# Layer-1 scale modulation moved from the TensorE stream to the VectorE stream, with a two-conditioning accumulator routine and retuned pump plans

A Trainium2 kernel in Tile, reviewed for correctness before it was run.

## The reference

~~~python
import jax, jax.numpy as jnp
from jax import lax
import numpy as np
D_MODEL = 2048
BATCH = 1
SEQ = 256
DEPTH = 4
GRID_W = 64
CTX_LEN = 256
N_MIXERS = 3
D_BRANCH = D_MODEL
NORM_EPS = 1e-6
FOURIER_GROUPS = 8
HEAD_DIM = 64
N_HEADS = D_BRANCH // HEAD_DIM
N_KV_HEADS = 4
GQA_GROUP = N_HEADS // N_KV_HEADS
WINDOW = 128
BLOCK = 128
BAND = 3 * BLOCK
ROPE_BASE = 10000.0
ATTN_SCALE = HEAD_DIM ** -0.5
NEG_INF = -1e30
ATTN_IN = (N_HEADS + 2 * N_KV_HEADS) * HEAD_DIM + D_BRANCH
CONV_WIDTH = 31
N_FOURIER_LAYERS = (DEPTH + 2) // 3
N_ATTN_LAYERS = (DEPTH + 1) // 3
N_CONV_LAYERS = DEPTH // 3
kernel_name = 'hybrid_fourier_window_conformer_dit'
def rms_norm(x, g):
    xf = x.astype(jnp.float32)
    y = xf * lax.rsqrt(jnp.mean(xf * xf, axis=-1, keepdims=True) + NORM_EPS)
    return (y * g.astype(jnp.float32)).astype(x.dtype)
def layer_norm(x, g, b):
    xf = x.astype(jnp.float32)
    mu = jnp.mean(xf, axis=-1, keepdims=True)
    var = jnp.mean(jnp.square(xf - mu), axis=-1, keepdims=True)
    y = (xf - mu) * lax.rsqrt(var + NORM_EPS) * g.astype(jnp.float32) + b.astype(jnp.float32)
    return y.astype(x.dtype)
def ada_modulation(cond, w, b):
    m = jax.nn.silu(cond) @ w + b
    return jnp.split(m, 3, axis=-1)
def axial_rope_tables(n_tokens):
    rows = n_tokens // GRID_W
    row = jnp.repeat(jnp.arange(rows), GRID_W).astype(jnp.float32)
    col = jnp.tile(jnp.arange(GRID_W), rows).astype(jnp.float32)
    quarter = HEAD_DIM // 4
    inv_freq = ROPE_BASE ** (-jnp.arange(quarter, dtype=jnp.float32) / quarter)
    ang_r = row[:, None] * inv_freq[None, :]
    ang_c = col[:, None] * inv_freq[None, :]
    ang = jnp.concatenate([ang_r, ang_r, ang_c, ang_c], axis=-1)
    return jnp.cos(ang), jnp.sin(ang)
def apply_rope(x, cos, sin):
    n = x.shape[1]
    bshape = (1, n) + (1,) * (x.ndim - 3) + (HEAD_DIM,)
    xf = x.astype(jnp.float32)
    xr = xf.reshape(x.shape[:-1] + (2, 2, HEAD_DIM // 4))
    rot = jnp.stack([-xr[..., 1, :], xr[..., 0, :]], axis=-2).reshape(x.shape)
    return (xf * cos.reshape(bshape) + rot * sin.reshape(bshape)).astype(x.dtype)
def fourier_mix(h, w_in, w_out):
    b, n, _ = h.shape
    u, z = jnp.split(h @ w_in, 2, axis=-1)
    ug = u.reshape(b, n, FOURIER_GROUPS, D_BRANCH // FOURIER_GROUPS).astype(jnp.float32)
    mixed = jnp.fft.fft2(ug, axes=(1, 3), norm='ortho').real
    y = mixed.reshape(b, n, D_BRANCH).astype(h.dtype) * jax.nn.silu(z)
    return y @ w_out
def conformer_conv_mix(h, w_in, dw_w, dw_b, ln_g, ln_b, w_out):
    a, a_gate, z = jnp.split(h @ w_in, 3, axis=-1)
    g = a * jax.nn.sigmoid(a_gate)
    pad = CONV_WIDTH // 2
    y = lax.conv_general_dilated(
        g, dw_w[:, None, :].astype(g.dtype), window_strides=(1,),
        padding=[(pad, pad)], dimension_numbers=('NWC', 'WIO', 'NWC'),
        feature_group_count=D_BRANCH) + dw_b
    y = jax.nn.silu(layer_norm(y, ln_g, ln_b))
    return (y * jax.nn.silu(z)) @ w_out
def split_qkvz(h, w_in):
    b, n, _ = h.shape
    proj = h @ w_in
    q_end = N_HEADS * HEAD_DIM
    k_end = q_end + N_KV_HEADS * HEAD_DIM
    v_end = k_end + N_KV_HEADS * HEAD_DIM
    q = proj[..., :q_end].reshape(b, n, N_KV_HEADS, GQA_GROUP, HEAD_DIM)
    k = proj[..., q_end:k_end].reshape(b, n, N_KV_HEADS, HEAD_DIM)
    v = proj[..., k_end:v_end].reshape(b, n, N_KV_HEADS, HEAD_DIM)
    z = proj[..., v_end:]
    return q, k, v, z
def sink_softmax(s, sink):
    s_sink = jnp.broadcast_to(sink[None, :, :, None, None], s.shape[:-1] + (1,))
    p = jax.nn.softmax(jnp.concatenate([s, s_sink], axis=-1), axis=-1)
    return p[..., :-1]
def window_attention_mix(h, hc, w_in, sink, w_out, cos, sin, with_ctx_out):
    b, n, _ = h.shape
    n_ctx = hc.shape[1]
    n_blocks = n // BLOCK
    q, k, v, z = split_qkvz(h, w_in)
    qc, kc, vc, zc = split_qkvz(hc, w_in)
    q = apply_rope(q, cos, sin) * ATTN_SCALE
    k = apply_rope(k, cos, sin)
    sink = sink.reshape(N_KV_HEADS, GQA_GROUP).astype(jnp.float32)
    pad = ((0, 0), (BLOCK, BLOCK), (0, 0), (0, 0))
    kp = jnp.pad(k, pad)
    vp = jnp.pad(v, pad)
    q_off = jnp.arange(BLOCK)[:, None]
    k_off = jnp.arange(BAND)[None, :] - BLOCK
    rel_ok = jnp.abs(q_off - k_off) <= WINDOW
    def block(bi):
        start = bi * BLOCK
        qb = lax.dynamic_slice_in_dim(q, start, BLOCK, axis=1)
        kb = lax.dynamic_slice_in_dim(kp, start, BAND, axis=1)
        vb = lax.dynamic_slice_in_dim(vp, start, BAND, axis=1)
        kpos = start + k_off
        valid = rel_ok & (kpos >= 0) & (kpos < n)
        s_loc = jnp.einsum('bqhgd,bkhd->bhgqk', qb, kb).astype(jnp.float32)
        s_loc = jnp.where(valid, s_loc, NEG_INF)
        s_ctx = jnp.einsum('bqhgd,bkhd->bhgqk', qb, kc).astype(jnp.float32)
        p = sink_softmax(jnp.concatenate([s_loc, s_ctx], axis=-1), sink).astype(v.dtype)
        return (jnp.einsum('bhgqk,bkhd->bqhgd', p[..., :BAND], vb)
                + jnp.einsum('bhgqk,bkhd->bqhgd', p[..., BAND:], vc))
    o = lax.map(block, jnp.arange(n_blocks))
    o = jnp.moveaxis(o, 0, 1).reshape(b, n, D_BRANCH)
    out = (o * jax.nn.silu(z)) @ w_out
    if not with_ctx_out:
        return out, None
    s_c = jnp.einsum('bqhgd,bkhd->bhgqk', qc * ATTN_SCALE, kc).astype(jnp.float32)
    p_c = sink_softmax(s_c, sink).astype(vc.dtype)
    oc = jnp.einsum('bhgqk,bkhd->bqhgd', p_c, vc).reshape(b, n_ctx, D_BRANCH)
    out_c = (oc * jax.nn.silu(zc)) @ w_out
    return out, out_c
def setup_inputs(seed: int = 0) -> dict:
    key = jax.random.key(seed)
    ks = jax.random.split(key, 20)
    f32 = jnp.float32
    def nrm(k, shape, s):
        return jax.random.normal(k, shape, f32) * s
    d, e = D_MODEL, D_BRANCH
    return {
        'x': nrm(ks[0], (BATCH, SEQ, d), 1.0),
        'c': nrm(ks[1], (BATCH, d), 1.0),
        'ctx': nrm(ks[2], (BATCH, CTX_LEN, d), 1.0),
        'c_ctx': nrm(ks[3], (d,), 1.0),
        'norm_g': 1.0 + nrm(ks[4], (DEPTH, d), 0.05),
        'ada_w': nrm(ks[5], (DEPTH, d, 3 * d), 0.5 * d ** -0.5),
        'ada_b': nrm(ks[6], (DEPTH, 3 * d), 0.02),
        'four_w_in': nrm(ks[7], (N_FOURIER_LAYERS, d, 2 * e), d ** -0.5),
        'four_w_out': nrm(ks[8], (N_FOURIER_LAYERS, e, d), e ** -0.5),
        'attn_w_in': nrm(ks[9], (N_ATTN_LAYERS, d, ATTN_IN), d ** -0.5),
        'attn_sink': nrm(ks[10], (N_ATTN_LAYERS, N_HEADS), 0.5),
        'attn_w_out': nrm(ks[11], (N_ATTN_LAYERS, e, d), e ** -0.5),
        'conv_w_in': nrm(ks[12], (N_CONV_LAYERS, d, 3 * e), d ** -0.5),
        'conv_dw_w': nrm(ks[13], (N_CONV_LAYERS, CONV_WIDTH, e), CONV_WIDTH ** -0.5),
        'conv_dw_b': nrm(ks[14], (N_CONV_LAYERS, e), 0.02),
        'conv_ln_g': 1.0 + nrm(ks[15], (N_CONV_LAYERS, e), 0.05),
        'conv_ln_b': nrm(ks[16], (N_CONV_LAYERS, e), 0.02),
        'conv_w_out': nrm(ks[17], (N_CONV_LAYERS, e, d), e ** -0.5),
        'final_g': 1.0 + nrm(ks[18], (d,), 0.05),
    }
def reference(x, c, ctx, c_ctx, norm_g, ada_w, ada_b, four_w_in, four_w_out,
              attn_w_in, attn_sink, attn_w_out, conv_w_in, conv_dw_w, conv_dw_b,
              conv_ln_g, conv_ln_b, conv_w_out, final_g):
    n_tokens = x.shape[1]
    cos, sin = axial_rope_tables(n_tokens)
    for i in range(DEPTH):
        kind, j = i % N_MIXERS, i // N_MIXERS
        with_ctx = i < DEPTH - 1
        shift, scale, gate = ada_modulation(c, ada_w[i], ada_b[i])
        h = rms_norm(x, norm_g[i]) * (1.0 + scale[:, None, :]) + shift[:, None, :]
        shift_c, scale_c, gate_c = ada_modulation(c_ctx, ada_w[i], ada_b[i])
        hc = rms_norm(ctx, norm_g[i]) * (1.0 + scale_c) + shift_c
        if kind == 0:
            o = fourier_mix(h, four_w_in[j], four_w_out[j])
            oc = fourier_mix(hc, four_w_in[j], four_w_out[j]) if with_ctx else None
        elif kind == 1:
            o, oc = window_attention_mix(h, hc, attn_w_in[j], attn_sink[j], attn_w_out[j],
                                         cos, sin, with_ctx)
        else:
            conv_args = (conv_w_in[j], conv_dw_w[j], conv_dw_b[j], conv_ln_g[j],
                         conv_ln_b[j], conv_w_out[j])
            o = conformer_conv_mix(h, *conv_args)
            oc = conformer_conv_mix(hc, *conv_args) if with_ctx else None
        x = x + gate[:, None, :] * o
        if with_ctx:
            ctx = ctx + gate_c * oc
    return rms_norm(x, final_g)
_drawn_inputs = setup_inputs
def setup_inputs(seed=0):
    import zlib
    import numpy as np
    out = dict(_drawn_inputs(seed))
    spreads = {}
    factors = {'ctx': 4.026,
     'norm_g': 3.09,
     'ada_b': 2.86,
     'attn_sink': 64.0,
     'conv_dw_b': 8.0,
     'conv_ln_g': 7.604,
     'conv_ln_b': 25.312}
    for name, (base, spread) in spreads.items():
        noise = np.random.default_rng([zlib.crc32(name.encode()), seed]).standard_normal(out[name].shape)
        drawn = base * np.exp(spread * noise) if base else spread * noise
        out[name] = __import__('jax').numpy.asarray(drawn.astype(out[name].dtype))
    for name, factor in factors.items():
        out[name] = (out[name] * factor).astype(out[name].dtype)
    return out
~~~

## The kernel before

This version passed the check below.

Parts that the change does not touch are left out, as marked.

~~~python
import math
from contextlib import ExitStack
import numpy as np
import concourse.bass as bass
import concourse.tile as tile
from concourse import mybir
from concourse.masks import make_identity
from concourse._compat import with_exitstack
F32 = mybir.dt.float32
F32R = mybir.dt.float32r
BF16 = mybir.dt.bfloat16
AF = mybir.ActivationFunctionType
ALU = mybir.AluOpType
AX = mybir.AxisListType
PSUM = bass.MemoryType.PSUM
P = 128
D = 2048
KT = D // P
EPS = 1e-6
TAPS = 31
PAD = TAPS // 2
SPLIT_PRIO = 300
A0U = 7.5
T0U = 6.5
T0O = 9
T1 = 14.25
T1O = 17.5
T2 = 20.25
T2Z = 21
T2O = 21
SA = 22
SV = 26
SV1 = 28
SV2 = 26
LASTK = 1
WI = 5
OWN = 1
BS = 3
BS3 = 0
JZ = 8
A0Z = 2
PB1 = 0
PB1O = 0
PB2 = 0
CSP = 15
LSP = 0
MSP = 0
T0A = 1
LNW = 4
EV3 = 2
RP = 300
RP2 = 0
FH = 300
FJ = 3
FK = 0
NS1 = 2
TZ = 3
PB3 = 4
AWB = 4
RB = 4
TB = 3
CH = 300
HPK = 6
@with_exitstack
def dit_kernel(ctx: ExitStack, tc: tile.TileContext, x, c, ctxt, c_ctx, norm_g, ada_w, ada_b,
               four_w_in, four_w_out, attn_w_in, attn_sink, attn_w_out, conv_w_in, conv_dw_w,
               conv_dw_b, conv_ln_g, conv_ln_b, conv_w_out, final_g, dft, rope, maskc, out):
    nc = tc.nc
    mm = nc.tensor.matmul
    cp = ctx.enter_context(tc.tile_pool(name="cp", bufs=1))
    wp = ctx.enter_context(tc.tile_pool(name="wp", bufs=1))
    ps_rs = ctx.enter_context(tc.tile_pool(name="ps_rs", bufs=1, space=PSUM))
    def rs_bank(n="rsb"):
        return ps_rs.tile([P, 512], F32, tag="rs", name=nm(n))
    def pool(st, name, space=None):
        kw = {} if space is None else {"space": space}
        return st.enter_context(tc.tile_pool(name=name, bufs=1, reuse_waits="tile", **kw))
# ... lines 78 to 81 left out
    def tmp(shape=(P, 512), dt=F32):
        return wp.tile(list(shape), dt, tag="tmp", bufs=TB, name=nm("tmp"))
    ident = cp.tile([P, P], F32, name="ident")
    make_identity(nc, ident)
    ones = cp.tile([P, P], F32, name="ones")
    nc.vector.memset(ones[:], 1.0)
    eps_t = cp.tile([P, 1], F32, name="eps_t")
    nc.vector.memset(eps_t[:], EPS)
    sel = cp.tile([P, 2], F32, name="sel")
    for o in range(2):
        nc.vector.tensor_reduce(sel[:, o:o + 1], ident[:, o:o + 97:32], axis=AX.X, op=ALU.add)
    sel8 = cp.tile([P, 8], F32, name="sel8")
    nc.vector.tensor_copy(sel8[:].rearrange("p (g o) -> p g o", g=4),
                          ident[:].rearrange("p (g r) -> p g r", g=4)[:, :, 0:2])
    one0 = cp.tile([P, 32], F32, name="one0")
    nc.gpsimd.memset(one0[:], 0.0)
    nc.gpsimd.memset(one0[:, 0:1], 1.0)
    csil = cp.tile([P, KT, 2], F32, name="csil")
    csil0 = cp.tile([P, 4, 32], F32, name="csil0")
    nc.gpsimd.memset(csil0[:], 0.0)
    adabT = cp.tile([P, 192], F32, name="adabT")
    ngT = cp.tile([P, 64], F32, name="ngT")
    colT = cp.tile([P, 64], F32, name="colT")
    modc = [cp.tile([P, 48, 2 if l < 2 else 1], F32, name=f"modc{l}") for l in range(4)]
    def rows_T(dst, srcs, q=nc.scalar):
        n = sum(s.shape[0] for s in srcs)
        t = tmp((P, P))
        o = 0
        for s in srcs:
            q.dma_start(t[o:o + s.shape[0], :], s)
            o += s.shape[0]
        pt = rs_bank("rt")
        nc.tensor.transpose(pt[:, :n], t[:n, :], ident[:n, :n])
        if dst is not None:
            nc.vector.tensor_copy(dst, pt[:, :n])
        return pt
    def w_rows(w, k0, c0, n=2):
        return w[k0 * P:(k0 + n) * P, c0:c0 + 512].rearrange("(k p) c -> p k c", p=P)
    def w_pairs(w, g, c0):
        return w[g * 256:(g + 1) * 256, c0:c0 + 512].rearrange("(p e) c -> p e c", e=2)
    wbox = [None, None, 0, None, 0]
    every = [0, 0]
    def w_piece(src, deint=False, lo_eng=None, n=2, prio=SPLIT_PRIO):
# ... lines 125 to 129 left out
        raw = pl.tile([P, 2, 512], F32, tag="raw", bufs=nb, name=nm("raw"))
        if isinstance(src, list):
            for b, v in enumerate(src):
                nc.sync.dma_start(raw[:, :, b * 256:(b + 1) * 256], v)
        else:
            nc.sync.dma_start(raw[:, 0:n, :], src)
        pl, nb = wbox[0], 2
        if wbox[1] is not None:
# ... lines 138 to 140 left out
        hi = pl.tile([P, 2, 512], F32R, tag="whi", bufs=nb, name=nm("whi"))
        lo = pl.tile([P, 2, 512], F32R, tag="wlo", bufs=nb, name=nm("wlo"))
# ... lines 143 to 190 left out
    def ada_tiles(k, n, j, pl, pa):
        w = 2 * P * n
        for q in range(4):
            if j == 0 and q > 1:
                aw = wp.tile([P, D // 2], F32, tag="aw", bufs=AWB, name=nm("aw"))[:].rearrange("p (k c) -> p k c", k=4)
            else:
                aw = pl.tile([P, 4, 512], F32, tag="aw", bufs=2, name=nm("aw"))
            for i in range(2):
                c0 = (1 - i) * D + P * k
                nc.sync.dma_start(aw[:, :, i * P * n:(i + 1) * P * n],
                                  ada_w[0, q * 512:(q + 1) * 512, c0:c0 + P * n].rearrange("(k p) c -> p k c", p=P))
            for g in range(4):
                cs = csil[:, 4 * q + g, :] if q else csil0[:, g, :]
                mm(pa[32 * g:32 * g + cs.shape[-1], :w], cs, aw[:, g, :w],
                   start=q == 0, stop=q == 3, skip_group_check=True)
            if q < 3:
                yield
        with tc.high_priority(offset=FH if j < FJ else 0):
            a = tmp()
            nc.scalar.copy(a[:, :w], pa[:, :w])
            for i in range(2 * n):
                mm(pa[:, 2 * i:2 * i + 2], a[:, i * P:(i + 1) * P], sel[:], start=True, stop=True)
            for i, c0 in enumerate((16 + k, k)):
                dst = modc[0][:, c0:c0 + n, :]
                nc.vector.tensor_add(dst, pa[:, 2 * n * i:2 * n * (i + 1)].rearrange("p (k o) -> p k o", o=2),
                                     adabT[:, c0:c0 + n].unsqueeze(2).to_broadcast([P, n, 2]))
                if i == 0:
                    nc.vector.scalar_tensor_tensor(dst, dst, 1.0, ngT[:, k:k + n].unsqueeze(2).to_broadcast([P, n, 2]),
                                                   op0=ALU.add, op1=ALU.mult)
        yield
    def ada_group(l, s, st):
        pa = acc = None
        for kt in range(KT):
            aw = st.get(l, s, kt)
            if st.pe:
                fp = pa is None
                if fp:
                    pa = psa_box[0].tile([P, 512], F32, tag="ada", name=nm("pa"))
                cs = csil[:, kt, :]
                if fp and kt < 4:
                    cs = csil0[:, kt, :]
                elif fp:
                    cs = wp.tile([P, 32], F32, name="cpad")[:]
                    nc.vector.memset(cs, 0.0)
                    nc.vector.tensor_copy(cs[:, 0:2], csil[:, kt, :])
                for g in range(4):
                    mm(pa[32 * g:32 * g + cs.shape[-1], :], cs, aw[g // 2][:, 512 * (g % 2):512 * (g % 2) + 512],
                       start=fp, stop=kt == KT - 1, skip_group_check=True)
            else:
                cc = csil[:, kt, 0:1]
                fd = acc is None
                if fd:
                    acc = cp.tile([P, D], F32, tag="adacc", name=nm("adacc"))
                w = D // 2
                for i in range(2):
                    cs = slice(w * i, w * i + w)
                    if fd:
                        ins = nc.vector.tensor_scalar(acc[:, cs], aw[i][:], cc, None, op0=ALU.mult)
                    else:
                        ins = nc.vector.scalar_tensor_tensor(acc[:, cs], aw[i][:], cc, acc[:, cs],
                                                             op0=ALU.mult, op1=ALU.add)
                    if ada_v.behind is not None:
                        tc.add_manual_dep(ins.ins, ada_v.behind.ins.name,
                                          mybir.DependencyInfo(mybir.DependencyClass.NoSync, mybir.DependencyReason.DATA),
                                          reason="the start of a layer goes first")
                        ada_v.behind = None
            yield
        no = 2 if acc is None else 1
        if acc is not None:
            fp = pa is None
            if fp:
                pa = rs_bank("pa")
            for g in range(4):
                mm(pa[32 * g:32 * g + 32, :], one0[:], acc[:, 512 * g:512 * g + 512],
                   start=fp, stop=True, skip_group_check=True)
        a = tmp()
        nc.scalar.copy(a[:], pa[:])
        for j in range(4):
            mm(pa[:, 8 * j:8 * j + 8], a[:, j * P:(j + 1) * P], sel8[:], start=True, stop=True, skip_group_check=True)
        no = min(no, 2 if l < 2 else 1)
        dst = modc[l][:, 16 * s:16 * s + 16, 0:no]
        c0 = 48 * l + 16 * s
        for o in range(no):
            dv = modc[l][:, 16 * s:16 * s + 16, o].rearrange("p (g j) -> p g j", g=4)
            nc.vector.tensor_add(dv, pa[:, :32].rearrange("p (j g o) -> p g j o", g=4, o=2)[:, :, :, o],
                                 adabT[:, c0:c0 + 16].rearrange("p (g j) -> p g j", g=4))
        if s == 1:
            g = ngT[:, 16 * l:16 * l + 16].unsqueeze(2).to_broadcast([P, 16, no])
            nc.vector.scalar_tensor_tensor(dst, dst, 1.0, g, op0=ALU.add, op1=ALU.mult)
        yield
    psa_box = [None]
    class Stream:
        def __init__(self, pe, todo):
            self.todo, self.done, self.credit, self.pe = todo, 0, 0.0, pe
            self.open, self.it = False, self.run()
            self.behind = None
        def get(self, l, s, kt):
            aw = []
            for h in range(2):
                t = wp.tile([P, D // 2], F32, tag="aw", bufs=AWB, name=nm("aw"))
                c0 = s * D + h * (D // 2)
                nc.sync.dma_start(t[:], ada_w[l, kt * P:(kt + 1) * P, c0:c0 + D // 2])
                aw.append(t)
            return aw
        def run(self):
            for l, s in self.todo:
                yield from ada_group(l, s, self)
        def pump(self, k):
            self.credit += k
            while self.credit >= 1 and self.done < KT * len(self.todo):
                self.credit -= 1
                self.close()
                next(self.it)
                self.done += 1
                self.open = self.done % KT == 0
        def close(self):
            if self.open:
                next(self.it)
                self.open = False
        def plan(self, quarters, steps):
            self.rate = max(0.0, (4 * quarters - self.done) / steps)
            self.goal = 4 * quarters
        def step(self):
            if self.done < self.goal:
                self.pump(self.rate)
            elif self.open:
                self.close()
        def until(self, l, s):
            need = KT * (self.todo.index((l, s)) + 1)
            self.credit = 0.0
            self.pump(max(0, need - self.done))
            if self.done == need:
                self.close()
    ada_a = Stream(True, [(0, 2), (1, 0), (1, 1)])
    ada_v = Stream(False, [(1, 2)] + [(l, s) for l in (2, 3) for s in range(3)])
    def shift(l, kt, o):
        return modc[l][:, kt, o:o + 1]
    def scale(l, kt, o):
        return modc[l][:, 16 + kt, o:o + 1]
    def gate(l, kt, o):
        return modc[l][:, 32 + kt, o:o + 1]
    def rstd_bc(sc, tag="ss", first=None):
        r = wp.tile([P, 4], F32, tag="rcol", bufs=2, name=nm("rcol"))
        nc.scalar.activation(r[:, :2], sc, AF.Sqrt, bias=eps_t[:], scale=1.0 / D)
        nc.vector.reciprocal(r[:, :2], r[:, :2])
        dg = tmp()
        nc.vector.tensor_scalar(dg[:, :P], ident[:], r[:, 0:1], None, op0=ALU.mult)
        nc.scalar.mul(dg[:, P:2 * P], ident[:], r[:, 1:2])
        pt = rs_bank("prs")
        mm(pt[:, :256], ones[:], dg[:, :256], start=True, stop=True)
        if first:
            first(pt[:, :256])
        rs = cp.tile([P, 256], F32, tag=tag, name=nm("rstd"))
        nc.scalar.copy(rs[:], pt[:, :256])
        return rs
    class Stats:
        def __init__(self, tag="ss", eng=None):
            self.k, self.tag, self.eng = 0, tag, eng or nc.vector
            self.ss = cp.tile([P, 256], F32, tag=tag, name=nm("ss"))
            self.last = []
        def add(self, src):
            dst = self.ss if self.k == 0 else tmp()
            nc.scalar.square(dst[:, :256], src)
            if self.k >= KT - LASTK:
                self.last.append(dst)
            elif self.k:
                self.eng.tensor_add(self.ss[:], self.ss[:], dst[:, :256])
            self.k += 1
            if self.k == KT - LASTK:
                self.pt = rs_bank("pss")
                self.col(self.ss)
            elif self.k > KT - LASTK:
                self.col(dst)
        def col(self, t):
            for m in range(2):
                mm(self.pt[:, m:m + 1], t[:, m * P:(m + 1) * P], ones[:, 0:1],
                   start=self.k == KT - LASTK and m == 0, stop=self.k == KT, skip_group_check=True)
        def cols(self):
            return self.pt
        def rstd(self, first=None):
            return rstd_bc(self.cols()[:, 0:2], self.tag, first)
    def sqrt_table(s):
        t = wp.tile([P, 4], F32, tag="rcol", bufs=2, name=nm("warm"))
        nc.scalar.activation(t[:, 0:1], s, AF.Sqrt)
    built = [None]
    def build_h(xt, rs, l, kt, o, hh, hl):
        t = tmp()
        n = xt.shape[-1]
        nc.vector.scalar_tensor_tensor(t[:, :n], xt, scale(l, kt, o), rs, op0=ALU.mult, op1=ALU.mult)
        nc.scalar.activation(hh, t[:, :n], AF.Identity, bias=shift(l, kt, o), scale=1.0)
        built[0] = nc.vector.scalar_tensor_tensor(hl, t[:, :n], shift(l, kt, o), hh.bitcast(F32),
                                                  op0=ALU.add, op1=ALU.subtract)
    hx = [None] * KT
    def new_hx(kt):
        hx[kt] = hxp.tile([P, 2, 256], F32R, tag=f"hx{kt}", name=nm("hx"))
        return hx[kt][:, 0, :], hx[kt][:, 1, :]
    def boundary(st, l, hold=False):
        def build(kt, rs):
            build_h(xT[kt][:], rs, l, kt, 0, *new_hx(kt))
# ... lines 390 to 392 left out
        with tc.high_priority(offset=CH):
            rs = st.rstd(first)
            for kt in range(2, HPK):
                build(kt, rs[:])
        ada_v.behind = built[0]
        if hold:
            yield
        for kt in range(HPK, KT):
            build(kt, rs[:])
    def split(hh, hl, src):
        nc.scalar.copy(hh, src)
        nc.vector.tensor_sub(hl, src, hh.bitcast(F32))
    xT = [cp.tile([P, 256], F32, name=f"xT{k}") for k in range(KT)]
    def load_dft(pl):
        raw = tmp()
        raw2 = tmp()
        hi = pl.tile([P, 896], F32R, name=nm("dfth"))
        lo = pl.tile([P, 896], F32R, name=nm("dftl"))
# ... lines 411 to 414 left out
    def fourier_u(accs, tabs, wk, psd, ys, w, dtag):
# ... lines 416 to 418 left out
        u2 = [wk.tile([P, 512], F32, tag=f"u{m}", name=nm("u")) for m in range(len(accs) - 2)]
        for t, b in zip(u2, accs[2:]):
            nc.scalar.copy(t[:], b[:])
        for s in range(w // 256):
            if s:
                us = split_r(u2)
            bs = [psd.tile([P, 512], F32, tag=dtag, bufs=2, name=nm("pb")) for _ in range(2)]
# ... lines 426 to 443 left out
            for e, (bh, bl) in enumerate(bsp):
                if e:
                    yield
                pm = psd.tile([P, 512], F32, tag=dtag, bufs=2, name=nm("pm"))
# ... lines 448 to 462 left out
    def split_r(ts, own=True):
        out = []
        for i, t in enumerate(ts):
            h, o = [rbox[0].tile([P, 512], F32R, tag="r", bufs=RB, name=nm("r")) if own or not i
# ... lines 467 to 488 left out
    hxp = ctx.enter_context(tc.tile_pool(name="hxp", bufs=1, reuse_waits="tile"))
# ... lines 490 to 493 left out
    cT = [pc_.tile([P, 2, 256], F32, tag=f"cT{k}", name=f"cT{k}") for k in range(8)]
# ... lines 495 to 508 left out
    def ada_start(j):
        return ada_tiles(*steps[j], j, aw0, psa_box[0].tile([P, 512], F32, tag="ada", name=nm("pa")))
    nat = [[], []]
    ssn = wp.tile([P, 16], F32, name="ssn")
    ssc = wp.tile([P, 4], F32, name="ssc")
    def load_nat(s, src, w, tags):
        for q in range(D // w):
            for m in range(2):
                t = hp.tile([P, w], F32, tag=tags[2 * q + m], name=nm("nat"))
                nc.sync.dma_start(t[:], src[0, m * P:(m + 1) * P, q * w:(q + 1) * w])
                nat[s].append(t)
    def to_channels(s, w):
        for i, t in enumerate(nat[s]):
# ... lines 522 to 528 left out
            if m:
                for kk in range(w // 256):
                    pt = psA.tile([P, 512], F32, tag="acc", bufs=4, name=nm("pxt"))
# ... lines 532 to 547 left out
    sq = [hxp.tile([P, 512], F32, tag=f"hx{8 + i}", name=nm("sq")) for i in range(8)]
# ... lines 549 to 560 left out
    h0 = [(hxp.tile([P, 512], F32R, tag=f"hx{k}", name=nm("hh")),
           hp.tile([P, 512], F32R, tag=f"hl{k}", name=nm("hl"))) for k in range(KT)]
    ys = [hp.tile([P, 2, 512], F32, tag=f"y{g}", name=f"y0_{g}") for g in range(8)]
# ... lines 564 to 573 left out
    for o in range(2):
        if o:
            rs[1] = to_channels(1, 512)
        cs = slice(256 * o, 256 * o + 256)
        with tc.high_priority(offset=CH):
            h_start(0, (o,))
        for cg in range(4):
            if cg % 2:
                next(nxt)
            banks = [psA.tile([P, 512], F32, tag="acc", bufs=4, name=nm("accz")) for _ in range(2)]
            for ci, (oo, first) in enumerate(outs2(banks)):
                hh, hl = (t[:, cs] for t in h0[0])
                a, b = (t[:, cg % 2, ci * P:(ci + 1) * P] for t in w0[cg // 2])
                mm(oo, a, hh, start=first, stop=False, skip_group_check=True)
                mm(oo, a, hl, start=False, stop=False, skip_group_check=True)
                mm(oo, b, hh, start=False, stop=True, skip_group_check=True)
            for i, b in enumerate(banks):
                nc.scalar.copy(ys[2 * cg + i][:, :, cs], b[:].rearrange("p (k n) -> p k n", k=2))
    rows_T(colT[:], [conv_dw_b.rearrange("o (k p) -> (o k) p", p=P),
                     conv_ln_g.rearrange("o (k p) -> (o k) p", p=P),
# ... lines 594 to 596 left out
    last = len(steps) - 1
    ada_v.plan(TZ, max(1, 4 * (last + 1 - JZ) - 4))
    ada_a.plan(A0Z, 4)
    for j, (k0, n) in enumerate(steps):
        if j == 0:
            continue
        nxt = ada_start(j + 1) if j < last else None
        for cg in range(4):
# ... lines 605 to 608 left out
            accs = [psA.tile([P, 512], F32, tag="acc", bufs=4, name=nm("accz")) for _ in range(4)]
            gemm_T(outs4(accs), lambda kt: w_piece(w_rows(wi, kt, D + cg * 512, n), deint=True, n=n), rhs0, (k0,),
                   span=(k0, k0 + n), n=n)
            if j >= JZ:
                ada_v.step()
            if j == last:
                ada_a.step()
            for ci in range(4):
                y = ys[2 * cg + ci // 2][:, ci % 2, :]
# ... lines 618 to 620 left out
    def pump0():
        between.step(2 if between.n < BS else 1)
        ada_a.step()
        ada_v.step()
    ada_a.plan(A0U, 32)
    ada_v.plan(T0U, 32)
    stp.close()
    wk = pool(l0, "wk0")
# ... lines 629 to 631 left out
    def split_y0(kt):
        yh[kt] = (hxp.tile([P, 512], F32R, tag=f"hx{kt}", name=nm("yh")),
                  hp.tile([P, 512], F32R, tag=f"hl{kt}", name=nm("yl")))
# ... lines 635 to 643 left out
    for cg in range(4):
        accs = [psA.tile([P, 512], F32, tag="acc", bufs=4, name=nm("accu")) for _ in range(4)]
# ... lines 646 to 649 left out
        between.step(2)
        pump0()
        cnt3[0] += 1
        if cnt3[0] == 5:
            between.finish()
            for kt in range(12, KT):
                split_y0(kt)
    cnt3[0] = 0
    while done[0] < 12:
        split_y0(done[0])
        done[0] += 1
    ada_a.until(0, 2)
    ada_a.plan(12, SA)
    ada_v.plan(T0O, SV)
    st, stc = Stats(), Stats("ssc")
    def res0(accs, cg, o):
        for ci in range(4):
            kt = 4 * cg + ci
            dst, sc = (cTk(kt), stc) if o else (xT[kt][:], st)
            nc.vector.scalar_tensor_tensor(dst, accs[ci][:, 256 * o:256 * o + 256], gate(0, kt, o), dst,
                                           op0=ALU.mult, op1=ALU.add)
            sc.add(dst)
    for cg in range(4):
        accs = [psA.tile([P, 512], F32, tag="acc", bufs=4, name=nm("acco")) for _ in range(4)]
        def piece(kt):
            return w_piece(w_pairs(four_w_out[0], kt // 2, cg * 512))
        def rhsy(kt):
            return yh[kt][0][:], yh[kt][1][:]
        gemm_T(outs4(accs), piece, rhsy, range(0, KT - 4 if cg == 3 else KT, 2), pump0 if cg else pump4)
        if cg == 3:
            sqrt_table(st.ss[:, 0:1])
            tail = {kt: piece(kt) for kt in range(KT - 4, KT, 2)}
            for o in range(2):
                cs = slice(256 * o, 256 * o + 256)
                gemm_T([(b[:, cs], False) for b in accs], tail.get,
                       lambda kt: (yh[kt][0][:, cs], yh[kt][1][:, cs]), range(KT - 4, KT, 2))
                res0(accs, cg, o)
                if o == 0:
                    ada_a.until(1, 1)
                    bnd = boundary(st, 1, True)
                    next(bnd)
        else:
            for o in range(2):
                res0(accs, cg, o)
    for _ in bnd:
        pass
    l0.close()
    l1 = ExitStack()
    hp = pool(l1, "h1")
    wk = pool(l1, "wk1")
    hc = [hp.tile([P, 2, 2, 256], F32R, tag=f"hc{k}", name=f"hc{k}") for k in range(8)]
# ... lines 701 to 706 left out
    ropet = wk.tile([P, 2, 2, 2, 64], F32, name="ropet")
    nc.scalar.dma_start(ropet[:], rope)
    mraw = tmp((P, 256))
    nc.scalar.dma_start(mraw[:, :256], maskc)
    maskb = wk.tile([P, 2, P], BF16, name="maskb")
    nc.vector.tensor_copy(maskb[:], mraw[:, :256].rearrange("p (m k) -> p m k", m=2))
    identb = wk.tile([P, P], BF16, name="identb")
    nc.vector.tensor_copy(identb[:], ident[:])
    sk1 = wk.tile([1, 32], F32, name="sk1")
    nc.scalar.dma_start(sk1[:], attn_sink)
    def do_rope(dst, src, heads, m, which):
        cosb = ropet[:, m, which, 0, :].unsqueeze(1).to_broadcast([P, heads, 64])
        sv = ropet[:, m, which, 1, :].rearrange("p (a b i) -> p a b i", a=2, b=2)
        t2 = tmp((P, 512))
        t2v = t2[:, :heads * 64]
        nc.vector.tensor_mul(dst, src.rearrange("p (h d) -> p h d", d=64), cosb)
        sr = src.rearrange("p (h a b i) -> p h a b i", a=2, b=2, i=16)
        tr = t2v.rearrange("p (h a b i) -> p h a b i", a=2, b=2, i=16)
        for b in range(2):
            nc.vector.tensor_mul(tr[:, :, :, b, :], sr[:, :, :, 1 - b, :],
                                 sv[:, :, b, :].unsqueeze(1).to_broadcast([P, heads, 2, 16]))
        nc.vector.tensor_add(dst, dst, t2v.rearrange("p (h d) -> p h d", d=64))
    wi = attn_w_in[0]
    at = ExitStack()
    wbox[3] = pool(l1, "wR")
    psA = pool(at, "psA1", PSUM)
    psS = pool(at, "psS1", PSUM)
    pump1 = ada_v.step
    every[:] = PB1, 0
    ada_v.plan(T1, 56)
    def accA(n):
        return psA.tile([P, 512], F32, tag="acc", bufs=3, name=nm(n))
    def psT(n):
        return psS.tile([P, 512], F32, tag="t", name=nm(n))
    def psSS(n):
        return psS.tile([P, 512], F32, tag="s", bufs=2, name=nm(n))
    nsink = wk.tile([P, 32], F32, name="nsink")
    kTh = [wk.tile([P, 512], F32R, name=f"kTh{g}") for g in range(4)]
    kTl = [wk.tile([P, 512], F32R, name=f"kTl{g}") for g in range(4)]
    vt = [wk.tile([P, 256], F32, tag=f"v{m}", name=f"v{m}") for m in range(4)]
    def do_q(g):
# ... lines 748 to 750 left out
        for m in range(2):
            qr = tmp()
            qrv = qr[:].rearrange("p (h d) -> p h d", d=64)
            do_rope(qrv, accs[m][:], 8, m, 0)
            t = wk.tile([P, 8, 2, 64], F32R, tag="qs", bufs=2, name=nm("qs"))
# ... lines 756 to 758 left out
        for i in range(4):
# ... lines 760 to 765 left out
            t = wk.tile([P, 512], F32R, tag="qT", bufs=4, name=nm("qT"))
            nc.scalar.copy(t[:], pt[:])
            qT.append(t)
        return qT
    def do_kv():
        for kt in range(KT):
            build_h(cTk(kt), rsc[:], 1, kt, 1, hc[kt // 2][:, 0, kt % 2, :], hc[kt // 2][:, 1, kt % 2, :])
        pt = psT("sinkp")
        mm(pt[:, :32], ones[0:1, :], sk1[:], start=True, stop=True)
        nc.vector.tensor_scalar(nsink[:], pt[:, :32], -1.0, None, op0=ALU.mult)
        accs = [accA("acckv"), psSS("acckv"), psSS("acckv"), psS.tile([P, 512], F32, tag="o", name="acckv")]
        gemm_N(accs, lambda kt: w_piece(w_rows(wi, kt, D)), lhs1, range(0, KT, 2))
        for m in range(4):
# ... lines 779 to 785 left out
            kd = wk.tile([P, 2, 4, 2, 64], F32R, tag="qs", bufs=2, name=nm("kd"))
# ... lines 787 to 800 left out
    def do_attn(g, qT):
        es, nmx, rsum = [], [], []
        for m in range(2):
            nmx.append(wk.tile([P, 8], F32, tag="nmx", bufs=4, name=nm("nmx")))
            rsum.append(wk.tile([P, 8], F32, tag="rsum", bufs=4, name=nm("rsum")))
        for i in range(4):
            pTs = []
            for h in (2 * i, 2 * i + 1):
                pT = hp.tile([P, 4, 2, P], F32, tag=f"hc{npt[0] % 8}", name=nm("pT"))
                npt[0] += 1
                pTs.append(pT)
                for m in range(2):
# ... lines 813 to 821 left out
                    pe = wk.tile([P, 512], F32, tag="pe", bufs=2, name=nm("pe"))
# ... lines 823 to 828 left out
            po = psS.tile([P, 512], F32, tag="o", name=nm("po"))
# ... lines 830 to 835 left out
            for m in range(2):
                e = wk.tile([P, 2], F32, tag="es", bufs=4, name=nm("es"))
# ... lines 838 to 841 left out
                eb = wk.tile([P, 2, 64], F32, tag="eb", bufs=2, name=nm("eb"))
# ... lines 843 to 845 left out
            rb = wk.tile([P, 256], F32, tag="rb", bufs=2, name=nm("rb"))
            nc.scalar.copy(rb[:], po[:, 256:])
            j = 4 * g + i
            if j % 2 == 0:
                on[j // 2] = pc_.tile([P, 2, 256], F32, tag=f"cT{j // 2}", name=nm("on"))
# ... lines 851 to 860 left out
    for g in range(4):
        accs = [accA("accz") for _ in range(2)]
        gemm_T(outs2(accs), lambda kt: w_piece(w_rows(wi, kt, 2560 + g * 512)), rhsx, range(0, KT, 2), pump1)
        for i in range(2):
# ... lines 865 to 868 left out
            t = hp.tile([P, 2, 2, 256], F32R, tag=f"hc{2 * g + i}", name=nm("yh1"))
# ... lines 870 to 875 left out
    def acc2(s, n=2):
        return [psA.tile([P, 512], F32, tag="acc", bufs=4, name=nm(s)) for _ in range(n)]
# ... lines 878 to 912 left out
    NP = 256 + 2 * PAD
    gp = [wk.tile([P, NP], F32, tag=f"gp{i}", name=f"gp{i}") for i in range(4)]
    for t in gp:
        nc.gpsimd.memset(t[:], 0.0)
    cv = [wk.tile([P, 256], F32, tag=f"cv{k}", name=f"cv{k}") for k in range(KT)]
    csum = wk.tile([P, 256], F32, name="csum")
    dwT = wk.tile([P, KT, 32], F32, name="dwT")
    def load_dw():
        for i in range(4):
            t = tmp((TAPS, 512))
            nc.scalar.dma_start(t[:TAPS, :], conv_dw_w[0, :, i * 512:(i + 1) * 512])
            pt = psD.tile([P, 512], F32, tag="cv", bufs=2, name=nm("pdw"))
# ... lines 925 to 935 left out
    def piece_ga(kt, cg):
        return w_piece([wi[kt * P:(kt + 2) * P, c0:c0 + 256].rearrange("(k p) c -> p k c", p=P)
                        for c0 in (cg * 256, D + cg * 256)], lo_eng=lo_eng())
    for cg in range(8):
        accs = acc2("accg")
        sa = wk.tile([P, 512], F32, tag="sa", bufs=2, name=nm("sa"))
        sg = wk.tile([P, 512], F32, tag="sg", bufs=2, name=nm("sg"))
        gemm_T(outs2(accs), lambda kt: piece_ga(kt, cg), rhsx, range(0, KT, 2), pump2)
        if cg == 0:
            load_dw()
        nc.scalar.copy(sa[:], accs[0][:])
        nc.scalar.activation(sg[:], accs[1][:], AF.Sigmoid)
        for ci in range(2):
# ... lines 949 to 951 left out
            pv = psD.tile([P, 512], F32, tag="cv", bufs=2, name=nm("pv"))
# ... lines 953 to 955 left out
            else:
                nc.vector.tensor_scalar(pv[:, :256], gt[:, 0:256], dwT[:, kt, 0:1], colT[:, kt:kt + 1],
                                    op0=ALU.mult, op1=ALU.add)
            for t in range(1, TAPS):
                nc.vector.scalar_tensor_tensor(pv[:, :256], gt[:, t:t + 256], dwT[:, kt, t:t + 1], pv[:, :256],
                                               op0=ALU.mult, op1=ALU.add)
            nc.scalar.copy(cv[kt][:], pv[:, :256])
            if kt == 0:
                nc.vector.tensor_copy(csum[:], pv[:, :256])
# ... lines 965 to 968 left out
    def ln_part():
        for _ in range(LNW):
            yield
        pmean = psD.tile([P, 512], F32, tag="cv", bufs=2, name="pmean")
        mm(pmean[:, :256], ones[:], csum[:], start=True, stop=True)
        mean = wk.tile([P, 256], F32, name="mean")
        nc.scalar.mul(mean[:], pmean[:, :256], 1.0 / D)
        st2 = Stats(eng=nc.gpsimd if LSP else None)
        yield
        for kt in range(KT):
            (nc.gpsimd if kt < MSP else nc.vector).tensor_sub(cv[kt][:], cv[kt][:], mean[:])
            st2.add(cv[kt][:])
            if kt % 3 == 2:
                yield
        rs2 = st2.rstd()
        yield
        for kt in range(KT):
            while kt >= len(zall):
                yield
            nc.vector.tensor_mul(cv[kt][:], cv[kt][:], rs2[:])
            nc.scalar.activation(cv[kt][:], cv[kt][:], AF.Silu, bias=colT[:, 32 + kt:33 + kt],
# ... lines 990 to 992 left out
            if kt % 2:
                yield
    ada_v.pe = False
    ada_v.plan(T2Z, 32)
    yh = [hp.tile([P, 2, 256], F32R, tag=f"yh{k}", name=f"yh2_{k}") for k in range(KT)]
    zall = []
# ... lines 999 to 1001 left out
    LNP = 0
    for cg in range(4):
# ... lines 1004 to 1006 left out
        for i in range(2):
            zt = wk.tile([P, 512], F32, tag="zt", bufs=8, name=nm("zt"))
# ... lines 1009 to 1012 left out
    between.finish()
    ada_v.plan(T2O, SV2)
    st = out_proj(2, lambda kt, cg: w_piece(w_rows(conv_w_out[0], kt, cg * 512)),
                  lambda kt: (yh[kt][:, 0, :], yh[kt][:, 1, :]), pump2, None)
    ada_v.until(3, 1)
    list(boundary(st, 3))
    l2.close()
    l3 = ExitStack()
    hp = pool(l3, "h3")
    wk = pool(l3, "wk3")
    psD = pool(l3, "psD3", PSUM)
    tabs = load_dft(wk)
    wi = four_w_in[1]
    ys = [hp.tile([P, 2, 256], F32, tag=f"y{g}", name=f"y3_{g}") for g in range(8)]
    yh = [hp.tile([P, 2, 256], F32R, tag=f"yh{k}", name=f"yh3_{k}") for k in range(KT)]
    ada_v.plan(28, 60)
    rbox[0] = wk
    def pump5():
        if EV3 == 0 or between.n % 2 == EV3 - 1:
            between.step()
        else:
            between.n += 1
        ada_v.step()
    def split_y3(cg):
        between.finish()
        for kt in range(4 * cg, 4 * cg + 4):
            split(yh[kt][:, 0, :], yh[kt][:, 1, :], ys[kt // 2][:, kt % 2, :])
    for cg in range(4):
# ... lines 1041 to 1049 left out
        gemm_N(accs, lambda kt: w_piece(w_rows(wi, kt, cg * 512)),
               lambda kt, m: (hx[kt][:, 0, m * P:(m + 1) * P], hx[kt][:, 1, m * P:(m + 1) * P]),
               range(0, KT, 2), ada_v.step)
        between.put(fourier_u(accs, tabs, wk, psD, ys[2 * cg:2 * cg + 2], 256, "cv"))
    ada_v.until(3, 2)
    cnt3 = [0]
    def pump6():
# ... lines 1057 to 1060 left out
    onat = [[wk.tile([P, 512], F32, name=f"on{m}_{q}") for q in range(4)] for m in range(2)]
    xg = {}
    def fin(kt):
        t = wk.tile([P, 256], F32, tag="xg", bufs=5, name=nm("xg"))
        nc.scalar.mul(t[:], xT[kt][:], colT[:, 48 + kt:49 + kt])
        xg[kt] = t
        if kt % 4 == 3:
            for m in range(2):
                pt = psD.tile([P, 512], F32, tag="cv", bufs=2, name=nm("pfin"))
                for k in range(4):
                    nc.tensor.transpose(pt[:, k * P:(k + 1) * P], xg[kt - 3 + k][:, m * P:(m + 1) * P], ident[:])
                nc.vector.tensor_copy(onat[m][kt // 4][:], pt[:])
    st = out_proj(3, lambda kt, cg: w_piece(w_pairs(four_w_out[1], kt // 2, cg * 512)),
                  lambda kt: (yh[kt][:, 0, :], yh[kt][:, 1, :]), pump6, fin)
    rf = wk.tile([P, 2], F32, name="rf")
    nc.scalar.activation(rf[:], st.cols()[:, 0:2], AF.Sqrt, bias=eps_t[:], scale=1.0 / D)
    nc.vector.reciprocal(rf[:], rf[:])
    for q in range(4):
        for m in range(2):
            nc.vector.tensor_scalar(onat[m][q][:], onat[m][q][:], rf[:, m:m + 1], None, op0=ALU.mult)
            nc.sync.dma_start(out[0, m * P:(m + 1) * P, q * 512:(q + 1) * 512], onat[m][q][:])
    l3.close()
    xs.close()
    wst.close()
def _dft():
    n = np.arange(128, dtype=np.float64)[:, None]
    s = np.arange(128, dtype=np.float64)[None, :]
    w = 2.0 * np.pi / 256.0
    cs = [(np.cos(w * n * (2 * s + e)), np.sin(w * n * (2 * s + e))) for e in range(2)]
    parts = [t for ct in cs for t in ct]
    parts += [cs[0][0][:, :65], cs[0][1][:, 1:64], cs[1][0][:, :64], cs[1][1][:, :64], -cs[1][0][:, :64], -cs[1][1][:, :64]]
    return np.ascontiguousarray((np.concatenate(parts, axis=1) / 16.0).astype(np.float32))
def _rope():
# ... lines 1094 to 1100 left out
    sgn = np.tile(np.repeat(np.array([-1.0, 1.0], np.float32), 16), 2)[None, :]
# ... lines 1102 to 1111 left out
_INS = ['x', 'c', 'ctx', 'c_ctx', 'norm_g', 'ada_w', 'ada_b', 'four_w_in', 'four_w_out', 'attn_w_in',
        'attn_sink', 'attn_w_out', 'conv_w_in', 'conv_dw_w', 'conv_dw_b', 'conv_ln_g', 'conv_ln_b',
        'conv_w_out', 'final_g']
_OUTS = [((1, 256, 2048), 'float32')]
def kernel(**inputs):
    import concourse.bacc as _bacc
    from concourse.bass_utils import run_bass_kernel_spmd as _run
    nc = _bacc.Bacc("TRN2", target_bir_lowering=False, num_devices=1)
    arrays, args = {}, []
    data = {n: np.ascontiguousarray(inputs[n]) for n in _INS}
    data.update(dft=_dft(), rope=_rope(), maskc=_mask())
    for name, a in data.items():
        arrays[f"in_{name}_dram"] = a
        args.append(nc.dram_tensor(f"in_{name}_dram", a.shape, mybir.dt.from_np(a.dtype), kind="ExternalInput").ap())
    for i, (shape, dtype) in enumerate(_OUTS):
        dt = mybir.dt.from_np(np.dtype(dtype))
        args.append(nc.dram_tensor(f"out_{i}_dram", shape, dt, kind="ExternalOutput").ap())
# ... lines 1129 to 1134 left out
~~~

## The change

The layer-1 scale modulation, needed for both the latent and the context conditioning vectors, moves out of the TensorE-driven stream `ada_a` to the head of the VectorE-driven stream `ada_v`. A new routine `ada_both` processes the 2048 columns in two halves. Each half keeps both conditionings side by side in the one 2048-wide `adacc` accumulator, and is then reduced over partitions and transposed with small matmuls. The plan constants are retuned for the longer vector stream, so that TensorE is relieved in layer 0 while each modulation is still ready before its layer.

~~~diff
--- before.py
+++ after.py
@@ -19,16 +19,17 @@
 EPS = 1e-6
 TAPS = 31
 PAD = TAPS // 2
 SPLIT_PRIO = 300
-A0U = 7.5
-T0U = 6.5
-T0O = 9
-T1 = 14.25
-T1O = 17.5
-T2 = 20.25
-T2Z = 21
-T2O = 21
+BOTH = (1, 1)
+A0U = 5.5
+T0U = 6
+T0O = 9.5
+T1 = 15
+T1O = 20
+T2 = 23.25
+T2Z = 24
+T2O = 24
 SA = 22
 SV = 26
 SV1 = 28
 SV2 = 26
@@ -53,9 +54,9 @@
 FH = 300
 FJ = 3
 FK = 0
 NS1 = 2
-TZ = 3
+TZ = 2
 PB3 = 4
 AWB = 4
 RB = 4
 TB = 3
@@ -277,8 +278,44 @@
         if s == 1:
             g = ngT[:, 16 * l:16 * l + 16].unsqueeze(2).to_broadcast([P, 16, no])
             nc.vector.scalar_tensor_tensor(dst, dst, 1.0, g, op0=ALU.add, op1=ALU.mult)
         yield
+    def ada_both(l, s, st):
+        w = D // 2
+        for h in range(2):
+            acc = cp.tile([P, D], F32, tag="adacc", name=nm("adacc"))
+            for k2 in range(0, KT, 2):
+                for kt in (k2, k2 + 1):
+                    aw = st.half(l, s, kt, h)
+                    for o in range(2):
+                        cs, cc = slice(w * o, w * o + w), csil[:, kt, o:o + 1]
+                        if kt == 0:
+                            ins = nc.vector.tensor_scalar(acc[:, cs], aw[:], cc, None, op0=ALU.mult)
+                        else:
+                            ins = nc.vector.scalar_tensor_tensor(acc[:, cs], aw[:], cc, acc[:, cs],
+                                                                 op0=ALU.mult, op1=ALU.add)
+                if k2 < KT - 2:
+                    yield
+            pa = rs_bank("pa")
+            for g in range(4):
+                mm(pa[32 * g:32 * g + 32, :], one0[:], acc[:, 512 * g:512 * g + 512],
+                   start=g == 0, stop=True, skip_group_check=True)
+            a = tmp()
+            nc.scalar.copy(a[:], pa[:])
+            for j in range(4):
+                mm(pa[:, 8 * j:8 * j + 8], a[:, j * P:(j + 1) * P], sel8[:], start=True, stop=True,
+                   skip_group_check=True)
+            c0 = 48 * l + 16 * s + 8 * h
+            for o in range(2):
+                dst = modc[l][:, 16 * s + 8 * h:16 * s + 8 * h + 8, o]
+                nc.vector.tensor_add(dst.rearrange("p (g j) -> p g j", g=2),
+                                     pa[:, :32].rearrange("p (j g o) -> p g j o", g=4, o=2)[:, 2 * o:2 * o + 2, :, 0],
+                                     adabT[:, c0:c0 + 8].rearrange("p (g j) -> p g j", g=2))
+                if s == 1:
+                    nc.vector.scalar_tensor_tensor(dst, dst, 1.0, ngT[:, 16 * l + 8 * h:16 * l + 8 * h + 8],
+                                                   op0=ALU.add, op1=ALU.mult)
+            yield
+        yield
     psa_box = [None]
     class Stream:
         def __init__(self, pe, todo):
             self.todo, self.done, self.credit, self.pe = todo, 0, 0.0, pe
@@ -291,11 +328,16 @@
                 c0 = s * D + h * (D // 2)
                 nc.sync.dma_start(t[:], ada_w[l, kt * P:(kt + 1) * P, c0:c0 + D // 2])
                 aw.append(t)
             return aw
+        def half(self, l, s, kt, h):
+            t = wp.tile([P, D // 2], F32, tag="aw", bufs=AWB, name=nm("aw"))
+            c0 = s * D + h * (D // 2)
+            nc.sync.dma_start(t[:], ada_w[l, kt * P:(kt + 1) * P, c0:c0 + D // 2])
+            return t
         def run(self):
             for l, s in self.todo:
-                yield from ada_group(l, s, self)
+                yield from (ada_both if (l, s) == BOTH else ada_group)(l, s, self)
         def pump(self, k):
             self.credit += k
             while self.credit >= 1 and self.done < KT * len(self.todo):
                 self.credit -= 1
@@ -320,10 +362,10 @@
             self.credit = 0.0
             self.pump(max(0, need - self.done))
             if self.done == need:
                 self.close()
-    ada_a = Stream(True, [(0, 2), (1, 0), (1, 1)])
-    ada_v = Stream(False, [(1, 2)] + [(l, s) for l in (2, 3) for s in range(3)])
+    ada_a = Stream(True, [(0, 2), (1, 0)])
+    ada_v = Stream(False, [BOTH, (1, 2)] + [(l, s) for l in (2, 3) for s in range(3)])
     def shift(l, kt, o):
         return modc[l][:, kt, o:o + 1]
     def scale(l, kt, o):
         return modc[l][:, 16 + kt, o:o + 1]
@@ -658,9 +700,9 @@
     while done[0] < 12:
         split_y0(done[0])
         done[0] += 1
     ada_a.until(0, 2)
-    ada_a.plan(12, SA)
+    ada_a.plan(8, SA)
     ada_v.plan(T0O, SV)
     st, stc = Stats(), Stats("ssc")
     def res0(accs, cg, o):
         for ci in range(4):
@@ -684,9 +726,10 @@
                 gemm_T([(b[:, cs], False) for b in accs], tail.get,
                        lambda kt: (yh[kt][0][:, cs], yh[kt][1][:, cs]), range(KT - 4, KT, 2))
                 res0(accs, cg, o)
                 if o == 0:
-                    ada_a.until(1, 1)
+                    ada_a.until(1, 0)
+                    ada_v.until(1, 1)
                     bnd = boundary(st, 1, True)
                     next(bnd)
         else:
             for o in range(2):
@@ -1024,9 +1067,9 @@
     tabs = load_dft(wk)
     wi = four_w_in[1]
     ys = [hp.tile([P, 2, 256], F32, tag=f"y{g}", name=f"y3_{g}") for g in range(8)]
     yh = [hp.tile([P, 2, 256], F32R, tag=f"yh{k}", name=f"yh3_{k}") for k in range(KT)]
-    ada_v.plan(28, 60)
+    ada_v.plan(32, 60)
     rbox[0] = wk
     def pump5():
         if EV3 == 0 or between.n % 2 == EV3 - 1:
             between.step()
~~~

## The check

The check is the build for the chip, then a run in the instruction-level simulator with its race detector on. The run must end, and the outputs must be finite and agree with the reference within bounds. The ways it can end:

A. it passes
B. a data race: two accesses to the same memory (SBUF, PSUM or DRAM) that nothing orders, a PSUM bank conflict among them
C. a semaphore race: a wait that different increments can meet, or an increment or clear that is not ordered with a wait and can change what the wait sees
D. deadlock or hang: instructions wait on each other for ever, whether the build finds the cycle, the simulator stops, or the run times out
E. NaN or inf turns up in an output or on the way
F. wrong values: finite, but they differ from the reference by more than the check allows
G. a read of memory that was never written or still holds another tile's data, or an access out of bounds
H. the build refuses the kernel: no space, an operand or instruction that the hardware rules do not allow, or a check of the builder such as low-precision accumulation
I. the chip stops the program with an error

## The review, before the run

**Generator counts (safe).** `ada_group` gives 16 yields plus one after its epilogue. `ada_both` gives, per half, 7 yields under `if k2 < KT - 2` plus one after the epilogue, so 16, and then a final `yield`. `pump` and `close` therefore stay aligned.

**Totals (safe).** `ada_v` now holds 8 groups, 128 steps, and `ada_v.plan(32, 60)` matches. `ada_a` holds 32 steps, and `plan(8, SA)` matches. `until(3, 1)` needs 112 from a goal of 96.

**Ordering of (1,1) (safe).** `TZ = 2` sets a goal of 8 and `T0U = 6` a goal of 24. Both halves should thus be finished in the layer-0 u phase, well before `boundary(st, 1, True)`. `ada_v.until(1, 1)` is then a no-op, so `pa` does not compete with `pss` for the single `rs` slot.

**Omitted `behind` dependency (safe).** It is None until the layer-1 boundary, after this group ends. It affects only ordering preference.

**Indices (safe).** `acc` block g covers conditioning o = g // 2 and 512 columns. The read `[:, 2 * o:2 * o + 2, :, 0]` takes row 32g. The destination `16 * s + 8 * h` plus (g, j) is the right channel tile. `adabT` and `ngT` slices match.

**Buffers (safe).** `adacc` has one slot; the second half's first write waits for the first half's reduction matmuls through Tile. Each `aw` tile has the existing tag and shape. At kt 0, `tensor_scalar` initialises both halves of `acc`.

**PSUM written-bits in the reduction (least trusted).** The old vector path reduced with `start=fp`, which has the same value for all four g and is true when the group has no `pa` yet. The new one is:

`mm(pa[32 * g:32 * g + 32, :], one0[:], acc[...], start=g == 0, stop=True, skip_group_check=True)`

The Trainium skill's "PSUM — Partial Sum Buffer" page says a starting matmul clears bits over the whole bank, but only in the 32-partition quadrants it writes. Each g here is a different quadrant. The start at g = 0 clears partitions 0–31 only. For g = 1, 2, 3, the matmul adds wherever an earlier user left the bit set.

The surrounding code supports that reading. The TensorE path of `ada_group` starts all four quadrants at its first kt and then accumulates. If a start cleared every quadrant, g = 3 would wipe the bits of g = 0..2 and that kt would be lost, yet the earlier version passed. `Stats.col` starts only m = 0, but both of its columns lie in the same quadrants, so that idiom does not carry over.

**What is stale.** `rs_bank` is one physical bank with `bufs=1`, and its users write all 128 partitions. From the visible code, the last one before half 0 is `rows_T(colT[:], ...)`, which sets columns 0–63. If the user were `rstd_bc` it would be 0–255.

Row 32 of that result holds depthwise bias, LayerNorm gain (about 7.6), LayerNorm bias and final gain. Quadrant 1 row 32 therefore becomes the true sum plus those values for latent channels 512–575. Quadrants 2 and 3 corrupt context channels 0–63 and 512–575.

For half 1, the last `sel8` matmul of half 0 cleared the bank and left bits on columns 24–31. Old modulation values are added there, in the same three quadrants.

`nc.scalar.copy(a[:], pa[:])` and the `sel8` matmuls carry the sums into `modc[1]`. Sixteen latent channels get a scale wrong by about 7.6, before multiplication by `norm_g` (about 3). Layer 1's `h` is visibly wrong, and the error reaches the output. The stale data is finite, so no NaN is expected. Tile orders the accesses, so no race is expected. `skip_group_check=True` silences the group check.

The remaining doubt is whether the simulator treats accumulation onto an earlier tile's bytes as a refused read instead.

Chances: A 8%, B 2%, C 1%, D 3%, E 4%, F 70%, G 9%, H 2%, I 1%.

Forecast: F.

## The result

The version read memory that it had not written, or went out of bounds.

~~~text
RuntimeError: Attempt to read data for psum tensor pa_416_2162 (id: 165) accessed memory that's potentially conflicting with
  - rt_123_608 (line 75, id: 41)
~~~

## The repair

A later version passed the same check. Against the failing version:

~~~diff
--- before.py
+++ after.py
@@ -292,19 +292,19 @@
                             ins = nc.vector.tensor_scalar(acc[:, cs], aw[:], cc, None, op0=ALU.mult)
                         else:
                             ins = nc.vector.scalar_tensor_tensor(acc[:, cs], aw[:], cc, acc[:, cs],
                                                                  op0=ALU.mult, op1=ALU.add)
                 if k2 < KT - 2:
                     yield
             pa = rs_bank("pa")
             for g in range(4):
                 mm(pa[32 * g:32 * g + 32, :], one0[:], acc[:, 512 * g:512 * g + 512],
-                   start=g == 0, stop=True, skip_group_check=True)
+                   start=True, stop=True, skip_group_check=True)
             a = tmp()
             nc.scalar.copy(a[:], pa[:])
             for j in range(4):
                 mm(pa[:, 8 * j:8 * j + 8], a[:, j * P:(j + 1) * P], sel8[:], start=True, stop=True,
                    skip_group_check=True)
             c0 = 48 * l + 16 * s + 8 * h
             for o in range(2):
                 dst = modc[l][:, 16 * s + 8 * h:16 * s + 8 * h + 8, o]
                 nc.vector.tensor_add(dst.rearrange("p (g j) -> p g j", g=2),
~~~

## Why

The fault is in the partition reduction of `ada_both`:

`mm(pa[32 * g:32 * g + 32, :], one0[:], acc[:, 512 * g:512 * g + 512], start=g == 0, stop=True, skip_group_check=True)`

The loop writes four blocks of 32 partitions, so each g lies in a quadrant of its own. Each is a complete result from a single matmul; nothing is summed over g. Only g = 0 carries a start. By the Trainium skill's "PSUM — Partial Sum Buffer" page, a start clears the written-bits of the bank only in the quadrants that matmul writes. Quadrants 1 to 3 therefore keep the bits of whoever used the bank before. Where a bit is set, the matmul adds to the old contents, which means it reads them.

The bank has a previous user because `rs_bank` draws from `ps_rs` with `bufs=1` and the single tag `rs`. In the failing file, line 75 is `return ps_rs.tile([P, 512], F32, tag="rs", name=nm(n))`, one line lower than before because `BOTH` was added. The name `rt` is the one `rows_T` passes in `pt = rs_bank("rt")`.

The order of events is this:

1. A `rows_T` call transposes rows into `pt[:, :n]` over all 128 partitions. That writes n columns and sets their bits in all four quadrants.
2. The slot passes to `pa`. Handing over a slot does not clear the bits.
3. The g = 0 matmul starts and overwrites quadrant 0.
4. A matmul with g above 0 meets set bits in its quadrant and reads bytes last written for `rt`. The simulator refuses: "Attempt to read data for psum tensor pa_416_2162 (id: 165) accessed memory that's potentially conflicting with" the `rt` tile.

The later `nc.scalar.copy(a[:], pa[:])` is an unlikely culprit. By then the four matmuls name all 128 partitions and all 512 columns of `pa`.

The repair is one line, `start=True` for every g. Each matmul now clears the bits of its own quadrant and overwrites. No quadrant's start disturbs another's, and nothing needs accumulating. This is also what the older vector path of `ada_group` does: its `start=fp` has the same value for all four g, and is true when the group has no `pa` yet. The repair is a cure and does not merely silence the check, because the stale bytes are no longer read. `skip_group_check=True` is unchanged.

Nothing else differs between the failing and the passing version. The new plan constants, the two stream lists, `half`, the yields, the `modc` indices and `ada_v.until(1, 1)` all stand in the version that passed, so none of them caused this failure.

The evidence leaves some things open. The message does not name the instruction, the g or the half. The first half is the likely place, since an `rt` tile is named. Which `rows_T` call made `rt_123_608` is not shown. How far the output would have been off, had the read been allowed, was not run.

## On a chip

Yes, on the PSUM page's account: in quadrants 1 to 3 the matmuls would add the previous user's finite values wherever bits were left set, with no error raised. Rows 32, 64 and 96 feed `modc[1]` through `sel8`, so layer 1's scale would be silently wrong; no chip run is shown.

## The review in hindsight

The review named the faulty line, the mechanism and the earlier tile: `start=g == 0` covers only quadrant 0, and the last user of the one `rs` bank is a `rows_T` result. The deciding step was comparing the loop with the old `start=fp`, the same for all four g, and setting that against the per-quadrant clear.

It then chose F, and the letter was wrong. The step that failed is "Layer 1's `h` is visibly wrong, and the error reaches the output." It follows the sums on to the output and assumes the simulator would carry out the addition. An accumulation reads its destination, and here the destination bytes belonged to a tile that had already given up the slot. The simulator refuses such a read, so the program stops, most likely at the matmul, before any value can be compared.

The review raised this itself as "the remaining doubt" and gave G 9%. Its own findings that the matmul adds where bits are still set, and that `rs_bank` is one bank with `bufs=1`, last written by another tile, were enough to prefer G. Its claim that the earlier tile came from the `colT` call is plausible, but the message confirms only an `rt` tile.

## What to carry to other kernels

When matmuls write different 32-partition quadrants of one PSUM bank, check what clears the written-bits in each quadrant; a start in one quadrant clears nothing in the others. A new tile in a reused bank inherits the written-bits of the last one, so check which bits are set when the first matmul reaches each quadrant and column range. A matmul that accumulates by mistake is also a read: where the bytes were last written for an earlier tile, the simulator stops there as a stale read, before wrong values can be compared.
